# A change to a kernel

A Trainium2 kernel in raw Bass. Each change is traced through the code before it is run; then its result is given, and at the end why.

## The inputs

From the reference program:

~~~python
D_MODEL = 2048
BATCH = 1
SEQ = 256
DEPTH = 1
HEAD_DIM = 128
N_HEADS = D_MODEL // HEAD_DIM
MIX_W = N_HEADS * HEAD_DIM
A_HEADS = 3 * N_HEADS // 8
C_HEADS = N_HEADS // 4
B_HEADS = N_HEADS - A_HEADS - C_HEADS
A_W = A_HEADS * HEAD_DIM
B_W = B_HEADS * HEAD_DIM
C_W = C_HEADS * HEAD_DIM
DIL_PATTERNS = ((128, 1), (512, 4), (2048, 16))
BAND_BLK = 128
NSA_KV = 2
NSA_GROUP = B_HEADS // NSA_KV
KV_W = NSA_KV * HEAD_DIM
CMP_LEN = 32
CMP_STRIDE = 16
SLC_LEN = 64
SLC_TOPN = 8
NSA_WINDOW = 512
FORCE = 1e4
MOBA_BLK = 256
MOBA_TOPK = 3
GATHER_QBLK = 16
REL_BUCKETS = 32
REL_MAX_DIST = 1024
PEER_HEADS = 8
PEER_NKEYS = 128
PEER_EXPERTS = PEER_NKEYS * PEER_NKEYS
PEER_DQ = 256
PEER_TOPK = 16
PEER_TOKBLK = 128
PLE_DIM = 256
EPS = 1e-6
PROJ_SPLITS = (A_W, A_W, A_W, B_W, KV_W, KV_W, KV_W, KV_W, KV_W, KV_W, 3 * B_HEADS, C_W, C_W, C_W)
PROJ_COLS = sum(PROJ_SPLITS)
PROJ_BOUNDS = tuple(int(c) for c in np.cumsum(PROJ_SPLITS)[:-1])
_drawn_inputs = setup_inputs
def setup_inputs(seed: int = 0) -> dict:
    key = jax.random.key(seed)
    k = jax.random.split(key, 20)
    f32 = jnp.float32
    def nrm(kk, shape, scale):
        return jax.random.normal(kk, shape, f32) * scale
    return {
        'x': nrm(k[0], (BATCH, SEQ, D_MODEL), 1.0),
        'p': nrm(k[1], (DEPTH, BATCH, SEQ, PLE_DIM), 1.0),
        'ln_mix': 1.0 + nrm(k[2], (DEPTH, D_MODEL), 0.02),
        'w_in': nrm(k[3], (DEPTH, D_MODEL, PROJ_COLS), D_MODEL ** -0.5),
        'cmp_wk': nrm(k[4], (DEPTH, CMP_LEN, HEAD_DIM, HEAD_DIM), (CMP_LEN * HEAD_DIM) ** -0.5),
        'cmp_wv': nrm(k[5], (DEPTH, CMP_LEN, HEAD_DIM, HEAD_DIM), (CMP_LEN * HEAD_DIM) ** -0.5),
        'cmp_pos': nrm(k[6], (DEPTH, CMP_LEN, HEAD_DIM), 0.1),
        'out_norm': 1.0 + nrm(k[7], (DEPTH, MIX_W), 0.02),
        'w_out': nrm(k[8], (DEPTH, MIX_W, D_MODEL), MIX_W ** -0.5),
        'rel_bias': nrm(k[9], (REL_BUCKETS, N_HEADS), 0.5),
        'ln_ffn': 1.0 + nrm(k[10], (DEPTH, D_MODEL), 0.02),
        'peer_wq': nrm(k[11], (DEPTH, D_MODEL, PEER_HEADS * PEER_DQ), D_MODEL ** -0.5),
        'peer_keys': nrm(k[12], (DEPTH, PEER_HEADS, 2, PEER_NKEYS, PEER_DQ // 2), (PEER_DQ // 2) ** -0.5),
        'peer_u': nrm(k[13], (DEPTH, PEER_EXPERTS, D_MODEL), D_MODEL ** -0.5),
        'peer_v': nrm(k[14], (DEPTH, PEER_EXPERTS, D_MODEL), PEER_HEADS ** -0.5),
        'ln_ple': 1.0 + nrm(k[15], (DEPTH, D_MODEL), 0.02),
        'ple_gate': nrm(k[16], (DEPTH, D_MODEL, D_MODEL), D_MODEL ** -0.5),
        'ple_proj': nrm(k[17], (DEPTH, PLE_DIM, D_MODEL), PLE_DIM ** -0.5),
        'ln_final': 1.0 + nrm(k[18], (D_MODEL,), 0.02),
    }
def setup_inputs(seed=0):
    import zlib
    import numpy as np
    out = dict(_drawn_inputs(seed))
    spreads = {}
    factors = {'out_norm': 2.83, 'ln_ffn': 8.617, 'ln_ple': 64.0, 'ln_final': 8.126}
    for name, (base, spread) in spreads.items():
        noise = np.random.default_rng([zlib.crc32(name.encode()), seed]).standard_normal(out[name].shape)
        drawn = base * np.exp(spread * noise) if base else spread * noise
        out[name] = __import__('jax').numpy.asarray(drawn.astype(out[name].dtype))
    for name, factor in factors.items():
        out[name] = (out[name] * factor).astype(out[name].dtype)
    return out
~~~

## The kernel

This version passes the check below. Parts that the changes do not touch are left out, as marked.

~~~python
import math
import numpy as np
import concourse.bass as bass
from concourse import mybir
SEQ, D, HD = 256, 2048, 128
P = 128
TT = SEQ // P
KT = D // P
A_H, B_H, C_H, KV = 6, 6, 4, 2
NH = A_H + B_H + C_H
GROUP = B_H // KV
GATES = 3 * B_H
# ... lines 13 to 18 left out
EPS = 1e-6
# ... lines 20 to 28 left out
UNITS = VCC + C_H
GATE_COL = QC * P
V_GROUPS = {u // 2 for u in (*range(VA, VA + A_H), *range(VS, VS + KV), *range(VW, VW + KV), *range(VCC, VCC + C_H))}
IN_ORDER = [KC // 2, VC // 2, *range(QB // 2, KC // 2), KS // 2, VS // 2, KW // 2, VW // 2,
# ... lines 33 to 37 left out
CHUNK_K, CHUNK_C = 8, 256
# ... lines 39 to 41 left out
RING = 4
# ... lines 43 to 51 left out
TOKB = 4
# ... lines 53 to 81 left out
class Steps:
    def __init__(self, eng, sem):
        self.eng, self.sem, self.n, self.base = eng, sem, 0, 0
    def did(self, ins):
        ins.then_inc(self.sem, 1)
        self.n += 1
    def wait(self):
        self.eng.wait_ge(self.sem, self.base + self.n)
    def wait_apart(self):
        self.wait()
        self.eng.nop(nofuse=True)
    def enter(self, turn, per_turn):
        self.before, self.per_turn = self.n, per_turn
# ... lines 95 to 98 left out
def build(nc, x, p, ln_mix, w_in, cmp_wk, cmp_wv, cmp_pos, out_norm, w_out, rel_bias, ln_ffn,
          peer_keys, peer_u, ln_ple, ple_gate, ple_proj, ln_final, table, xt, gmix_in, v_gathered, v_dense, wq_packed, out):
    fp32, f32r, i32, u32 = mybir.dt.float32, mybir.dt.float32r, mybir.dt.int32, mybir.dt.uint32
    ALU, ACT, AX = mybir.AluOpType, mybir.ActivationFunctionType, mybir.AxisListType
# ... lines 103 to 113 left out
    KB = 1024
    hres = at("hres", 0, [P, TT, D])
    xn = at("xn", 16 * KB, [P, TT, D])
# ... lines 117 to 120 left out
    gain = at("gain", 32 * KB, [P, D])
    bias = at("bias", 16 * KB, [P, NH, RLEN])
    raw = [at(f"raw{r}", (40 + 8 * r) * KB, [P, CHUNK_K, CHUNK_C]) for r in range(RING)]
    whi = [at(f"whi{b}", (72 + 8 * b) * KB, [P, CHUNK_K, CHUNK_C], f32r) for b in range(2)]
    wlo = [at(f"wlo{b}", (88 + 8 * b) * KB, [P, CHUNK_K, CHUNK_C], f32r) for b in range(2)]
    xthi = at("xthi", 104 * KB, [P, KT, SEQ], f32r)
    xtlo = at("xtlo", 120 * KB, [P, KT, SEQ], f32r)
# ... lines 128 to 165 left out
    pp = at("pp", 136 * KB, [P, TT, D])
    squares = at("squares", 160 * KB, [P, TT, D])
    sig = [at(f"sig{b}", (152 + 2 * b) * KB, [P, TT * CHUNK_C]) for b in range(2)]
# ... lines 169 to 210 left out
    ssq = place("ssq", [P, TT])
    rstd = place("rstd", [P, TT])
# ... lines 213 to 225 left out
    ssqs = place("ssqs", [P, TT, D // CHUNK_C])
# ... lines 227 to 229 left out
    banks = nc.alloc_psum_tensor("banks", [P, 8, 512], fp32)
    bank = [banks[:, b, :] for b in range(8)]
    X_BANKS = [(4, 8), (0, 4)]
    iotap = bank[2][:, 0:NKEYS]
    v_blocks = [slice(sum(VCOLS[:b]), sum(VCOLS[:b + 1])) for b in range(VBLK)]
# ... lines 235 to 237 left out
    ppdram = nc.dram_tensor("p_projected", (P, TT, D), fp32, kind="Internal").ap()
    def sem(name):
        return nc.alloc_semaphore(name)
# ... lines 241 to 249 left out
    norms = ["mix", "ffn", "ple", "fin"]
    norm_sq = {n: sem(f"{n}_squared") for n in norms[:3]}
    norm_root = {n: sem(f"{n}_root") for n in norms[:3]}
    norm_done = {n: sem(f"{n}_normed") for n in norms}
# ... lines 254 to 256 left out
    stages = ["in", "out", "wq", "gate"]
    landed = [sem(f"weights_landed{r}") for r in range(RING)]
    hi_ready = {s: sem(f"{s}_whi") for s in stages if s != "wq"}
    lo_ready = {s: sem(f"{s}_wlo") for s in stages if s != "wq"}
    mm_done = {s: sem(f"{s}_products") for s in stages}
    evac = {s: sem(f"{s}_evacuated") for s in stages}
    NG = {"in": UNITS * P // CHUNK_C, "out": D // CHUNK_C, "wq": D // CHUNK_C, "gate": D // CHUNK_C}
    TURNS_BEFORE = {s: sum(NG[t] // 2 for t in stages[:n]) for n, s in enumerate(stages)}
# ... lines 265 to 273 left out
    g_sq, g_sum, g_root, g_rstd = sem("group_squares"), sem("group_sums"), sem("group_root"), sem("group_rstd")
# ... lines 275 to 282 left out
    tsl_mm, tsl_sb = [[sem(f"{n}{t}") for t in range(TT)] for n in ("slots_transposed", "slots_copied")]
    hot_dist, hot_unit = sem("hot_distances"), sem("hot_units")
    hot_ready, weighted = sem("tile0_one_hots"), sem("tile1_weighted_one_hots")
    hot2_ready = sem("tile1_one_hots")
    spread_mm, spread_sb = [[sem(f"{n}{t}") for t in range(TT)] for n in ("spread_products", "spread_copied")]
    v_landed = [sem(f"v_landed{r}") for r in range(VRING)]
    chi_ready, clo_ready, vhi_ready, vlo_ready = sem("chi_ready"), sem("clo_ready"), sem("vhi_ready"), sem("vlo_ready")
    v_hi_mm, v_lo_mm = sem("v_hi_products"), sem("v_lo_products")
    vidx_ready, v_used = sem("vidx_ready"), sem("v_rows_used")
    U_FETCHES = PEER_H * TT * TOPK // GRING
    coef_ready, pp_out, pp_in, p_in = sem("coef_ready"), sem("pp_out"), sem("pp_in"), sem("p_in")
# ... lines 294 to 299 stand in the diff
    T_BANKS = [(6, 7), (2, 5)]
    CALLS = calls()
    NC_ = len(CALLS)
    CMP_PARTS = 4
    CALL_AT = {2 * AT_GROUP[VW // 2] + 2 + c: c for c in range(3 * B_H + A_H)}
    CALL_AT |= {2 * AT_GROUP[KCC // 2 + 1] + 1 + n: 3 * B_H + A_H + n for n in range(C_H)}
    IN_CHUNKS = 2 * NG["in"]
    GATE_AT, GATE_TR_AT, CMP_AT, CMP_TR_AT = 3, 5, (12, 13, 15, 17), (18, 19)
    CMP_LOAD_AT = (8, 10, 12, 14)
    LAST_B, LAST_A = 2 * AT_GROUP[VW // 2] + 1 + 3 * B_H, 2 * AT_GROUP[VW // 2] + 1 + 3 * B_H + A_H
    SQUARE_B_AT, SUM_AT = LAST_B + 3, (LAST_B + 4, LAST_A + 3)
# ... lines 311 to 328 left out
    WIDE_TURNS = 3
    WIDE_BANKS = {"out": [(0, 1), (4, 5)], "gate": [(0, 1), (3, 4)]}
    def wide(chunk_tile):
        return chunk_tile[:, :, :].rearrange("p (a b) c -> p a (b c)", b=2)
    def group_sum(stage, g):
        n, h = divmod(g, 2)
        if n < WIDE_TURNS:
            a = WIDE_BANKS[stage][n % 2][0]
            return banks[:, a:a + TT, h * CHUNK_C:(h + 1) * CHUNK_C]
        return bank[WIDE_BANKS[stage][n % 2][h]][:, :].rearrange("p (t c) -> p t c", t=TT)
    def products_for(g):
        return RING * (g // 2 + 1) if g // 2 < WIDE_TURNS else 2 * g + 2
    def weights_of(stage):
        return {"in": w_in, "out": w_out, "gate": ple_gate}[stage]
    block = nc.Block()
    with block:
        @block.sync
        def _(sp):
            sp.dma_start(gmix[:, :], gmix_in).then_inc(gain_in, 16)
            for c in range(XP):
                sp.dma_start(xraw[:, c * XK:(c + 1) * XK, :], xt[:, c * XK:(c + 1) * XK, :]).then_inc(xt_in[c], 16)
                n, h = divmod(c, 2)
                col = IN_ORDER[n // 2] * CHUNK_C
                sp.dma_start(raw[n][:, h * XK:(h + 1) * XK, :], w_in[0, c * XK * P:(c + 1) * XK * P, col:col + CHUNK_C]
                             .rearrange("(k q) c -> q k c", q=P)).then_inc(landed[n] if h else half_in[n], 16)
            def stream(stage, ngroups, after=None, between=None):
                w = weights_of(stage)
                view = w[0].rearrange("(h k q) c -> q h k c", q=P, k=CHUNK_K)
                wide_view = w[0].rearrange("(h k q) c -> q h k c", q=P, k=CHUNK_K // 2)
                def turn(i, peeled, narrow=False):
                    for r in range(RING):
                        if not peeled:
                            sp.wait_ge(lo_ready[stage], i * RING + r - RING + 1)
                        elif after:
                            sp.wait_ge(lo_ready[after], 2 * NG[after] - RING + r + 1)
                        col = (2 * i + r // 2) * CHUNK_C
                        if stage == "gate" and not peeled:
                            sp.nop(nofuse=True)
                        if narrow:
                            sp.dma_start(raw[r][:, :, :], view[:, r % 2, :, bass.ds(col, CHUNK_C)])\
                                .then_inc(landed[r], 16)
                        else:
                            sp.dma_start(wide(raw[r]), wide_view[:, r, :, bass.ds(2 * i * CHUNK_C, 2 * CHUNK_C)])\
# ... lines 372 to 375 left out
                if stage == "gate":
                    sp.wait_ge(clo_ready, NKEYS)
                    sp.wait_ge(pp_out, 16)
                    sp.dma_start(pp[:, :, :], ppdram).then_inc(pp_in, 16)
                for i in range(1, ngroups // 2):
                    turn(i, False, narrow=i >= WIDE_TURNS)
            for n in range(IN_CHUNKS):
                g, half, r = IN_ORDER[n // 2], n % 2, n % RING
                if n >= RING:
                    sp.wait_ge(lo_ready["in"], n - RING + 1)
                col = g * CHUNK_C + (GATES if g >= QC // 2 else 0)
                rows_ = slice(half * CHUNK_K * P, (half + 1) * CHUNK_K * P)
                if n >= 2:
                    sp.dma_start(raw[r][:, :, :], w_in[0, rows_, col:col + CHUNK_C].rearrange("(k q) c -> q k c", q=P))\
# ... lines 390 to 393 left out
                if n in CMP_LOAD_AT:
                    kv, part = divmod(CMP_LOAD_AT.index(n), 2)
                    ls = slice(part * CMP_LEN // 2, (part + 1) * CMP_LEN // 2)
# ... lines 397 to 400 left out
            def x_once_more():
                sp.wait_ge(s_pv, NC_)
                for tt in range(TT):
                    sp.dma_start(hres[:, tt, :], x[0, tt * P:(tt + 1) * P, :]).then_inc(x_in, 16)
            stream("out", NG["out"], after="in", between=x_once_more)
            sp.wait_ge(s_biased, 2 * NC_)
            sp.dma_start(gain[:, :], ln_ffn[0:1, :].partition_broadcast(P)).then_inc(gain_in, 16)
# ... lines 408 to 412 left out
            for j in range(WQ_PER * NG["wq"]):
                slot = j % WQ_RING
                if j < WQ_RING:
                    sp.wait_ge(lo_ready["out"], 2 * NG["out"] - RING + j + 1)
                if j >= WQ_RING:
                    sp.wait_ge(mm_done["wq"], j - WQ_RING + 1)
                if j == WQ_RING + 2:
                    sp.wait_ge(norm_done["ffn"], 1 + 4 * TT)
                    pproj_load(1)
                sp.dma_start(wqraw[slot][:, :, :], wq_packed[:, j, :, :]).then_inc(landed[slot], 16)
            sp.wait_ge(norm_done["ffn"], 1 + 4 * TT)
            sp.wait_ge(mm_done["wq"], WQ_PER * NG["wq"])
# ... lines 425 to 432 left out
                if c >= VRING:
                    sp.wait_ge(v_lo_mm, c - VRING + 1)
                v_load(c, c)
                if c == VRING - 1:
                    sp.wait_ge(pp_sb, 8 + TT)
                    sp.wait_ge(eaten, PEER_STEPS * TOPK)
                    sp.dma_start(ppdram, pp_keep[:, :, :]).then_inc(pp_out, 16)
            with sp.Fori(1, V_TURNS) as i:
                for r in range(VBODY):
                    sp.wait_ge(v_lo_mm, VBODY * i + r - VRING + 1)
                    v_load(VBODY * i + r, r)
# ... lines 444 to 451 stand in the diff
            sp.wait_ge(out_sem, 16 * 2 * TT)
        @block.gpsimd
        def _(pool):
            pool.memset(ident[:, :], 0.0).then_inc(pool_step, 1)
            pool.memset(valid[:, :], 1.0).then_inc(pool_step, 1)
            pool.memset(ones[:, :], 1.0).then_inc(const_ready, 1)
            pool.iota(iota[:, :], [[1, NKEYS]], base=0, channel_multiplier=0,
                      allow_small_or_imprecise_dtypes=True).then_inc(const_ready, 1)
            pool.wait_ge(pool_step, 2)
            pool.affine_select(out=ident[:, :], in_=ident[:, :], compare_op=ALU.not_equal, fill=1.0, base=0,
# ... lines 462 to 471 left out
            def split_first_lo(stage):
                pool.wait_ge(hi_ready[stage], 1)
                pool.tensor_tensor(wlo[0][:, :, :], raw[0][:, :, :], whi[0][:, :, :].bitcast(fp32), ALU.subtract)\
                    .then_inc(lo_ready[stage], 1)
# ... lines 476 to 479 left out
            pool.wait_ge(evac["in"], 2)
            pool.wait_ge(small_sb, 2)
            for kv, unit in ((0, KC), (1, VC)):
                for g in range(KV):
                    a = pr[:, unit + g, :]
                    win = bass.AP(tensor=a.tensor, offset=a.offset, ap=[a.ap[0], [1, CMP_LEN], [CMP_STRIDE, NCMP]])
                    pool.tensor_tensor(xcmp[:, kv, :, g, :], win, post[:, :, None].broadcast_to([P, CMP_LEN, NCMP]),
                                       ALU.add).then_inc(xcmp_ready, 1)
# ... lines 488 to 493 left out
            pool.wait_ge(evac["in"], 4)
            pool.dma_start(bias[:, :, P:RLEN], tile1).then_inc(bias_in, 16)
            pool.wait_ge(evac["in"], 6)
            pool.dma_start(bias[:, :, 0:P], tile0).then_inc(bias_in, 16)
            first_b, first_a = SQ_UNIT[GROUPS[2][0]], SQ_UNIT[GROUPS[0][0]]
            def add_units(into, other, n):
                return pool.tensor_tensor(pr[:, into:into + n, :], pr[:, into:into + n, :], pr[:, other:other + n, :],
                                          ALU.add)
# ... lines 502 to 512 left out
            def unpack(s):
# ... lines 514 to 518 left out
                ps.did(pool.tensor_tensor(pick[:, :, :, :], bidxf[:, :, :, None].broadcast_to([P, 2, TOPK, TOPK]),
                                          iota[:, None, None, 0:TOPK].broadcast_to([P, 2, TOPK, TOPK]), ALU.subtract))
                ps.wait_apart()
                ps.did(pool.tensor_scalar(pick[:, :, :, :], pick[:, :, :, :], 0.0, None, ALU.is_equal))
                ps.wait_apart()
            def look_up():
                ps.did(pool.tensor_tensor(pick[:, :, :, :], pick[:, :, :, :],
# ... lines 526 to 544 left out
            def fetch(pairs, peeled, last=False, ring=rows):
                for b in range(2):
# ... lines 547 to 549 left out
                    for k in range(TOPK):
# ... lines 551 to 554 left out
                        dst = ring[slot]
# ... lines 556 to 566 left out
            pool.wait_ge(mm_done["out"], 2 * NG["out"])
# ... lines 568 to 573 left out
            pool.wait_ge(mm_done["wq"], WQ_PER * NG["wq"])
# ... lines 575 to 583 left out
            def v_fetch(i, half, first=False, last=False):
                idx, count = vidx[half], VBODY // 2
                c0 = VBODY * i + half * count
                pool.wait_ge(vidx_ready, 2 * i + half + 1)
# ... lines 588 to 601 left out
            def weigh_hots(i, m):
# ... lines 603 to 605 left out
                pool.tensor_tensor(hot2[1][m][:, :, :], hot2[1][m][:, :, :],
                                   tsl[1][:, 2, bass.ds(TOKB * q, TOKB)][:, :, None].broadcast_to([P, TOKB, NKEYS]),
                                   ALU.mult).then_inc(weighted, 1)
# ... lines 609 to 626 left out
            for g in range(NG["gate"] - 1):
                pool.wait_ge(ple_added, g + 1)
                cols = slice(g * CHUNK_C, (g + 1) * CHUNK_C)
                pool.tensor_tensor(xn[:, :, cols], hres[:, :, cols],
                                   gain[:, None, cols].broadcast_to([P, TT, CHUNK_C]), ALU.mult).then_inc(gained, 1)
        @block.scalar
        def _(act):
# ... lines 634 to 638 left out
            def half_high(c):
# ... lines 640 to 642 left out
                act.copy(whi[n][:, ks, :], raw[n][:, ks, :]).then_inc(hi_ready["in"] if h else half_hi, 1)
            def split_hi(stage, turn, r, peeled):
                act.wait_ge(landed[r], 16 * (TURNS_BEFORE[stage] + turn + 1))
                if not (peeled and r < 2):
                    act.wait_ge(mm_done[stage], RING * turn + r - 1)
                act.copy(whi[r % 2][:, :, :], raw[r][:, :, :]).then_inc(hi_ready[stage], 1)
# ... lines 649 to 681 left out
            def root_x():
                act.wait_ge(norm_root["mix"], 1)
                act.activation(rstdb[:, :], rstdb[:, :], ACT.Sqrt).then_inc(norm_root["mix"], 1)
# ... lines 685 to 687 left out
            def take(n):
                g, acc = IN_ORDER[n], bank[n % 2]
                act.wait_ge(mm_done["in"], 2 * n + 2)
                act.wait_ge(evac["in"], n)
# ... lines 692 to 696 left out
                last.then_inc(evac["in"], 1)
            def exps(c):
# ... lines 699 to 703 left out
                for tt, cols in ((0, slice(0, w0)), (1, slice(w0, w))):
                    act.activation(pb[c % 3][:, cols], sc[c % 2][:, cols], ACT.Exp, bias=negmax[c % 2][:, tt:tt + 1],
                                   accum_out=zsum[c % 2][:, tt:tt + 1]).then_inc(s_prob, 1)
# ... lines 707 to 721 left out
            def group_root(n):
                m = Y_ORDER.index(n)
                act.wait_ge(g_root, m + 1)
                act.activation(orms[:, n, :], orms[:, n, :], ACT.Sqrt).then_inc(g_rstd, 1)
            def y_high(n):
# ... lines 727 to 729 left out
                act.copy(xthi[:, a:b, :], heads(n, Q_UNIT)).then_inc(y_hi, 1)
            for j in range(IN_CHUNKS + 1):
# ... lines 732 to 740 left out
                if j + 2 == IN_CHUNKS:
                    act.wait_ge(mm_done["in"], IN_CHUNKS - 1)
                    split_hi("out", 0, 0, True)
                if j == GATE_AT:
                    act.wait_ge(gate_scaled, 1)
                    act.activation(gatest[:, :], gatest[:, :], ACT.Sigmoid).then_inc(gate_sig, 1)
# ... lines 747 to 758 left out
            act.wait_ge(mm_done["in"], IN_CHUNKS)
# ... lines 760 to 764 left out
            def rows_hi(g):
                act.wait_ge(tr_done["ffn"], g + 1)
                for u in range(2):
                    k = 2 * g + u
                    act.activation(xf[:, k, :], bank[2 + g % 2][:, u * SEQ:(u + 1) * SEQ], ACT.Copy,
                                   scale=gaint[:, 0, k:k + 1]).then_inc(tr_hi["ffn"], 1)
            def row_squares(g):
                act.wait_ge(evac["out"], g + 1)
# ... lines 773 to 775 left out
                for tt in range(TT):
                    act.activation(fsq[g % 4][:, tt, :], hres[:, tt, cols], ACT.Square,
                                   accum_out=ssqs[:, tt, g:g + 1]).then_inc(norm_sq["ffn"], 1)
# ... lines 779 to 796 left out
            def take_queries(g):
                act.wait_ge(mm_done["wq"], WQ_PER * (g + 1))
                if g >= 4:
                    act.wait_ge(sc_mm, g - 3)
                act.copy(qt[:, g % 4, :, :], bank[g % 2][:, :].rearrange("p (u t) -> p u t", u=2)).then_inc(evac["wq"], 1)
            def take_scores(g):
                act.wait_ge(sc_mm, g + 1)
                for tt in range(TT):
                    act.activation(scores[:, tt * PEER_H + g, :, :],
                                   bank[2 + g % 2][:, 2 * tt * NKEYS:2 * (tt + 1) * NKEYS].rearrange("p (c k) -> p c k", c=2),
                                   ACT.Copy, scale=rstd[:, tt:tt + 1]).then_inc(sc_sb, 1)
# ... lines 808 to 818 left out
            def copy_x(tt):
                act.copy(xps[tt][:, :], xn[:, tt, :]).then_inc(x_copied, 1)
            def copy_first_x():
                act.wait_ge(kt_sb, 4)
                act.wait_ge(norm_done["ffn"], 1 + 4)
# ... lines 824 to 831 left out
            act.activation(rstd[:, :], ssq[:, :], ACT.Sqrt).then_inc(norm_root["ffn"], 1)
            act.wait_ge(norm_done["ffn"], 1)
            take_queries(0)
            act.wait_ge(sc_mm, 1)
            act.activation(s1[:, :, :], bank[2][:, 0:2 * NKEYS].rearrange("p (c k) -> p c k", c=2),
                           ACT.Copy, scale=rstd[:, 0:1]).then_inc(s1_ready, 1)
# ... lines 838 to 870 left out
            act.wait_ge(norm_done["ffn"], 1 + 4 * TT)
# ... lines 872 to 879 left out
            def tile0_hots(q, m, peeled):
# ... lines 881 to 893 left out
                for a in range(TOKB):
                    act.activation(h[1][:, a, :], h[1][:, a, :], ACT.Copy,
                                   scale=tsl[0][:, 2, bass.ds(TOKB * q + a, 1)]).then_inc(hot_ready, 1)
# ... lines 897 to 944 left out
            for r in range(2):
                split_hi("gate", 0, r, True)
            act.wait_ge(small_sb, 3)
            for n, blk in enumerate(T_BLOCKS):
                for j in range(2):
                    act.wait_ge(tr_done["ple"], 2 * n + j + 1)
                    for u in range(2):
                        k = 4 * blk + 2 * j + u
                        act.activation(xthi[:, k, :], bank[T_BANKS[n % 2][j]][:, u * SEQ:(u + 1) * SEQ], ACT.Copy,
                                       scale=gaint[:, 1, k:k + 1]).then_inc(tr_hi["ple"], 1)
            act.wait_ge(v_used, TT * SLOTS)
            act.wait_ge(sums_added, TT * VBLK)
            for tt in range(TT):
                act.activation(squares[:, tt, :], hres[:, tt, :], ACT.Square, accum_out=ssq[:, tt:tt + 1])\
                    .then_inc(norm_sq["ple"], 1)
            act.wait_ge(norm_root["ple"], 1)
            act.activation(rstd[:, :], ssq[:, :], ACT.Sqrt).then_inc(norm_root["ple"], 1)
            act.wait_ge(norm_done["ple"], 1)
            def group_squares(group):
                cols = bass.ds(group * CHUNK_C, CHUNK_C)
                for tt in range(TT):
                    act.activation(squares[:, tt, cols], hres[:, tt, cols], ACT.Square,
                                   accum_out=ssqs[:, tt, bass.ds(group, 1)]).then_inc(ple_sq, 1)
            def sigmoid_out(group, parity):
                act.wait_ge(mm_done["gate"], products_for(group))
                first = isinstance(group, int) and group == 0
                if not first:
                    act.wait_ge(ple_added, group)
                for tt in range(TT):
                    cols = slice(tt * CHUNK_C, (tt + 1) * CHUNK_C)
                    act.activation(sig[parity][:, cols], group_sum("gate", group)[:, tt, :], ACT.Sigmoid, scale=rstd[:, tt:tt + 1])\
                        .then_inc(evac["gate"], 1)
                if not first:
                    group_squares(group - 1)
            for j in range(2, 2 * NG["gate"]):
                split_hi("gate", j // RING, j % RING, j < RING)
                if j >= 5 and j % RING in (1, 2):
# ... lines 982 to 996 stand in the diff
            st = Steps(dve, dve_step)
            def norm_piece(name, b):
                tt, cols = b // 4, slice(b % 4 * 512, (b % 4 + 1) * 512)
                dve.scalar_tensor_tensor(out=xn[:, tt, cols], in0=hres[:, tt, cols], scalar=rstd[:, tt:tt + 1],
                                         in1=gain[:, cols], op0=ALU.mult, op1=ALU.mult).then_inc(norm_done[name], 1)
            def take_lo(c):
                dve.wait_ge(tr_hi["mix"], c + 1)
                for k in range(c * XK, (c + 1) * XK):
                    last = dve.scalar_tensor_tensor(out=xtlo[:, k, :], in0=xraw[:, k, :], scalar=gmix[:, k:k + 1],
                                                    in1=xthi[:, k, :].bitcast(fp32), op0=ALU.mult, op1=ALU.subtract)
                last.then_inc(tr_lo["mix"], 1)
            def half_low(c):
                n, h = divmod(c, 2)
                dve.wait_ge(hi_ready["in"] if h else half_hi, n + 1)
                ks = slice(h * XK, (h + 1) * XK)
                dve.tensor_tensor(wlo[n][:, ks, :], raw[n][:, ks, :], whi[n][:, ks, :].bitcast(fp32), ALU.subtract)\
                    .then_inc(lo_ready["in"] if h else half_lo, 1)
# ... lines 1014 to 1017 left out
            def add_squares():
                for c in range(XP):
                    dve.wait_ge(norm_sq["mix"], c + 1)
                    a, b = xsq[:, c * XK:c * XK + XK // 2, :], xsq[:, c * XK + XK // 2:(c + 1) * XK, :]
                    st.did(dve.tensor_tensor(xpart[:, c, :, :], a, b, ALU.add))
                for n in (2, 1):
                    st.wait()
                    st.did(dve.tensor_tensor(xpart[:, 0:n, :, :], xpart[:, 0:n, :, :], xpart[:, n:2 * n, :, :], ALU.add))
                st.wait()
                dve.tensor_tensor(xpart[:, 0, 0, :], xpart[:, 0, 0, :], xpart[:, 0, 1, :], ALU.add).then_inc(xt_part, 1)
            def root_x():
                dve.wait_ge(xt_ss, 1)
                dve.tensor_scalar(rstdb[:, :], bank[5][:, 0:SEQ], 1.0 / D, EPS, ALU.mult, ALU.add)\
                    .then_inc(norm_root["mix"], 1)
                dve.wait_ge(norm_root["mix"], 2)
                dve.reciprocal(rstdb[:, :], rstdb[:, :]).then_inc(norm_done["mix"], 1)
                dve.wait_ge(norm_done["mix"], 1)
            def take_scaled(n):
                g, acc = IN_ORDER[n], bank[n % 2]
                dve.wait_ge(mm_done["in"], 2 * n + 2)
                if n:
                    dve.wait_ge(evac["in"], n)
                if n == AT_GROUP[QA // 2]:
                    dve.wait_ge(cmp_mm, 1)
                dve.tensor_tensor(pr[:, 2 * g:2 * g + 2, :], acc[:, :].rearrange("p (u t) -> p u t", u=2),
                                  rstdb[:, None, :].broadcast_to([P, 2, SEQ]), ALU.mult).then_inc(evac["in"], 1)
# ... lines 1044 to 1054 left out
            def in_lo(n):
                dve.wait_ge(hi_ready["in"], n + 1)
                dve.tensor_tensor(wlo[n % 2][:, :, :], raw[n % RING][:, :, :], whi[n % 2][:, :, :].bitcast(fp32),
                                  ALU.subtract).then_inc(lo_ready["in"], 1)
            def biased(c):
# ... lines 1060 to 1063 left out
                if kind == "full":
                    w, w0 = RLEN, P
                    spans = [(slice(0, RLEN), bias[:, bh, :])]
                else:
                    w, w0 = NCMP0 + NCMP, NCMP0
                    spans = [(slice(0, w0), bias[:, bh, CMP_LEN - 1:P:CMP_STRIDE]),
                             (slice(w0, w), bias[:, bh, P + CMP_LEN - 1:RLEN:CMP_STRIDE])]
# ... lines 1071 to 1073 left out
                st.wait()
# ... lines 1075 to 1077 left out
            def normalise(c):
                _, _, _, _, _, kind, gate, _, _ = CALLS[c]
# ... lines 1080 to 1082 left out
                st.wait()
                if gate is not None:
                    st.did(dve.tensor_tensor(r[:, :], r[:, :], gates[:, :, gate], ALU.mult))
                    st.wait()
                if kind == "cmp":
                    st.did(dve.tensor_tensor(r[:, 0:1], r[:, 0:1], valid[:, :], ALU.mult))
                    st.wait()
# ... lines 1090 to 1101 left out
            def scale_heads(n):
                st.wait()
                for h in range(*GROUPS[n]):
                    o = pr[:, Q_UNIT[h], :]
                    dve.scalar_tensor_tensor(out=o, in0=o, scalar=ongt[:, h:h + 1], in1=orms[:, n, :],
                                             op0=ALU.mult, op1=ALU.mult).then_inc(y_ready, 1)
            def y_both(n):
                a, b = GROUPS[n]
                dve.wait_ge(mm_done["in"], IN_CHUNKS)
                dve.wait_ge(y_ready, sum(GROUPS[k][1] - GROUPS[k][0] for k in Y_ORDER[:Y_ORDER.index(n) + 1]))
                st.did(dve.tensor_copy(xthi[:, a:b, :], heads(n, Q_UNIT)))
                st.wait()
# ... lines 1114 to 1120 left out
            def out_lo(j):
                dve.wait_ge(hi_ready["out"], j + 1)
                dve.tensor_tensor(wlo[j % 2][:, :, :], raw[j % RING][:, :, :], whi[j % 2][:, :, :].bitcast(fp32),
                                  ALU.subtract).then_inc(lo_ready["out"], 1)
            dve.wait_ge(const_ready, 4)
            for j in range(IN_CHUNKS):
# ... lines 1127 to 1140 left out
                if j == GATE_AT:
# ... lines 1142 to 1145 left out
                    dve.tensor_copy(rstd[:, :], bank[5][:, SEQ:SEQ + TT * P:P]).then_inc(rstd_tr, 1)
# ... lines 1147 to 1183 left out
            def add_mixer(group, parity):
                dve.wait_ge(mm_done["out"], products_for(group))
# ... lines 1186 to 1188 left out
                dve.tensor_tensor(hres[:, :, cols], hres[:, :, cols],
                                  group_sum("out", group), ALU.add).then_inc(evac["out"], 1)
# ... lines 1191 to 1236 left out
            def split_pairs(s):
                st.wait()
# ... lines 1239 to 1249 left out
            def coefficients(s, b):
                dve.wait_ge(gate_exp, s + 1)
                st.did(dve.reciprocal(gsum[b][:, :], gsum[b][:, :]))
                st.wait()
# ... lines 1254 to 1257 left out
            def peer_step(turn, b, tt, first=False, last=False, ring=rows):
                s = 2 * turn + b
                for k in range(TOPK):
                    dve.wait_ge(fetched[k % GRING], (s * (TOPK // GRING) + k // GRING + 1) * 16)
                    r = ring[k % GRING]
                    dve.scalar_tensor_tensor(out=r[:, :], in0=r[:, :], scalar=1.0, in1=xps[tt][:, :], op0=ALU.mult,
                                             op1=ALU.mult, accum_out=dots[b][:, k:k + 1]).then_inc(eaten, 1)
# ... lines 1265 to 1281 left out
            def name_first_experts():
# ... lines 1283 to 1288 left out
                st.wait()
                st.did(dve.tensor_tensor(pick[:, :, :, :], pick[:, :, :, :],
                                         topf[:, :, None, :].broadcast_to([P, 2, TOPK, TOPK]), ALU.mult))
                st.wait()
                st.did(dve.tensor_reduce(picked[:, :, :], pick[:, :, :, :], AX.X, ALU.add))
                st.wait()
                st.did(dve.scalar_tensor_tensor(out=bidxf[:, 1, :], in0=picked[:, 0, :], scalar=float(NKEYS),
                                                in1=picked[:, 1, :], op0=ALU.mult, op1=ALU.add))
                st.wait()
# ... lines 1298 to 1300 left out
                st.wait()
                dve.wait_ge(routed, 1)
            STEP_WORK = ROUTE_STEPS + 1
            dve.wait_ge(norm_sq["ffn"], TT * NG["out"])
            st.did(dve.tensor_reduce(ssq[:, :], ssqs[:, :, :], AX.X, ALU.add))
            st.wait()
            dve.tensor_scalar(ssq[:, :], ssq[:, :], 1.0 / D, EPS, ALU.mult, ALU.add).then_inc(norm_root["ffn"], 1)
            dve.wait_ge(norm_root["ffn"], 2)
            dve.reciprocal(rstd[:, :], rstd[:, :]).then_inc(norm_done["ffn"], 1)
            dve.wait_ge(norm_done["ffn"], 1)
# ... lines 1311 to 1343 left out
            st.wait()
# ... lines 1345 to 1351 left out
            def use_v_row(i, r, tt, peeled):
# ... lines 1353 to 1356 left out
                dve.scalar_tensor_tensor(out=hres[:, tt, 0:VGATH], in0=vrow[n % VROWS][:, :],
                                         scalar=slot_coef[:, bass.ds(VBODY * i + r + tt * SLOTS, 1)],
                                         in1=hres[:, tt, 0:VGATH], op0=ALU.mult, op1=ALU.add).then_inc(v_used, 1)
# ... lines 1360 to 1376 left out
            for b in range(VBLK):
                for tt in range(TT):
                    dve.wait_ge(v_final, TT * b + tt + 1)
                    cols = hres[:, tt, VGATH + v_blocks[b].start:VGATH + v_blocks[b].stop]
                    dve.tensor_tensor(cols, cols, bank[tt * VBLK + VBLK - 1 - b][:, 0:VCOLS[b]], ALU.add)\
                        .then_inc(sums_added, 1)
            dve.wait_ge(small_sb, 3)
            for n, blk in enumerate(T_BLOCKS):
                for j in range(2):
                    for u in range(2):
                        k = 4 * blk + 2 * j + u
                        dve.wait_ge(tr_hi["ple"], 4 * n + 2 * j + 2)
                        dve.scalar_tensor_tensor(out=xtlo[:, k, :], in0=bank[T_BANKS[n % 2][j]][:, u * SEQ:(u + 1) * SEQ],
                                                 scalar=gaint[:, 1, k:k + 1], in1=xthi[:, k, :].bitcast(fp32),
                                                 op0=ALU.mult, op1=ALU.subtract).then_inc(tr_lo["ple"], 1)
            def ple_root():
                dve.wait_ge(norm_sq["ple"], TT)
                dve.tensor_scalar(ssq[:, :], ssq[:, :], 1.0 / D, EPS, ALU.mult, ALU.add).then_inc(norm_root["ple"], 1)
                dve.wait_ge(norm_root["ple"], 2)
                dve.reciprocal(rstd[:, :], rstd[:, :]).then_inc(norm_done["ple"], 1)
            def add_ple(group, parity):
                dve.wait_ge(evac["gate"], TT * group + TT)
                cols = bass.ds(group * CHUNK_C, CHUNK_C)
                g = sig[parity][:, :].rearrange("p (t c) -> p t c", t=TT)
                st.did(dve.tensor_tensor(g, g, pp[:, :, cols], ALU.mult))
                st.wait()
                dve.tensor_tensor(hres[:, :, cols], hres[:, :, cols], g, ALU.add).then_inc(ple_added, 1)
            def run_gate():
                stage = "gate"
                def split_lo(i, r):
                    dve.wait_ge(hi_ready[stage], RING * i + r + 1)
                    dve.tensor_tensor(wlo[r % 2][:, :, :], raw[r][:, :, :], whi[r % 2][:, :, :].bitcast(fp32),
                                      ALU.subtract).then_inc(lo_ready[stage], 1)
                dve.wait_ge(lo_ready[stage], 1)
                split_lo(0, 1)
                ple_root()
                split_lo(0, 2)
                split_lo(0, 3)
                for j in range(RING, 2 * NG[stage]):
                    split_lo(j // RING, j % RING)
                    if j % RING in (1, 2):
# ... lines 1418 to 1440 stand in the diff
                pe.wait_ge(lo_ready[stage], RING * i + r + 1)
                if stage == "gate" and i == 0 and r == RING // 2:
                    pe.wait_ge(tr_lo["ple"], KT)
                if r == 0 and i >= 2:
                    pe.wait_ge(evac[stage], 2 * (i - 1) * (TT if stage == "gate" else 1))
                hi, lo = wide(whi[r % 2]), wide(wlo[r % 2])
                for k in range(CHUNK_K // 2):
                    kk = r * CHUNK_K // 2 + k
                    for u in range(TT):
                        cols = slice(u * P, (u + 1) * P)
                        dst = bank[WIDE_BANKS[stage][i % 2][u]][:, :]
                        parts = [(xthi[:, kk, cols], hi[:, k, :]), (xthi[:, kk, cols], lo[:, k, :]),
                                 (xtlo[:, kk, cols], hi[:, k, :])]
                        for n, (a, b) in enumerate(parts):
                            last = pe.matmul(dst, a, b, start=kk == 0 and n == 0, stop=kk == KT - 1 and n == 2)
                last.then_inc(mm_done[stage], 1)
            def chunk(stage, i, r):
                acc = bank[WIDE_BANKS[stage][i % 2][r // 2]]
                pe.wait_ge(lo_ready[stage], RING * i + r + 1)
                if r == 0:
                    pe.wait_ge(evac[stage], 2 * (i - 1) * (TT if stage == "gate" else 1))
                for k in range(CHUNK_K):
                    kk = r % 2 * CHUNK_K + k
                    for u in range(2):
                        cols = slice(u * P, (u + 1) * P)
                        start = r % 2 == 0 and k == 0 and u == 0
                        stop = r % 2 == 1 and k == CHUNK_K - 1
                        hi, lo = whi[r % 2], wlo[r % 2]
                        dst = acc[:, u * SEQ:(u + 1) * SEQ]
                        parts = [(xthi[:, kk, cols], hi[:, k, :]), (xthi[:, kk, cols], lo[:, k, :]),
                                 (xtlo[:, kk, cols], hi[:, k, :])]
                        for n, (a, b) in enumerate(parts):
                            last = pe.matmul(dst, a, b, start=start and n == 0, stop=stop and n == 2,
                                             skip_group_check=True)
                last.then_inc(mm_done[stage], 1)
# ... lines 1476 to 1478 left out
            def turn_rstd():
                pe.wait_ge(norm_done["mix"], 1)
# ... lines 1481 to 1491 left out
            def in_chunk(j):
                n, half = j // 2, j % 2
                g, acc, hi, lo = IN_ORDER[n], bank[n % 2], whi[j % 2], wlo[j % 2]
                if j < 2:
                    pe.wait_ge(half_lo, j + 1)
                else:
                    pe.wait_ge(lo_ready["in"], j + 1)
                if half == 0 and n >= 2:
                    pe.wait_ge(evac["in"], n - 1)
                for k in range(CHUNK_K):
                    kk = half * CHUNK_K + k
                    if j < 2 and k % XK == 0:
                        pe.wait_ge(tr_lo["mix"], kk // XK + 1)
                    if j < 2 and k == XK:
                        pe.wait_ge(lo_ready["in"], j + 1)
                    if j == 2 and k == XK:
                        sum_squares()
                    for u in range(2):
                        cols = slice(u * P, (u + 1) * P)
                        if g in V_GROUPS:
                            parts = [(xthi[:, kk, cols], hi[:, k, :]), (xthi[:, kk, cols], lo[:, k, :]),
                                     (xtlo[:, kk, cols], hi[:, k, :])]
# ... lines 1514 to 1520 left out
                last.then_inc(mm_done["in"], 1)
# ... lines 1522 to 1558 left out
            def projected(*units):
                pe.wait_ge(evac["in"], max(AT_GROUP[u // 2] for u in units) + 1)
# ... lines 1561 to 1573 left out
            def score(c):
# ... lines 1575 to 1577 left out
                dst = bank[2 + c % 2]
# ... lines 1579 to 1590 left out
            def transpose_probs(c):
# ... lines 1592 to 1595 left out
                dst, pr_ = bank[4], pb[c % 3]
# ... lines 1597 to 1603 left out
            def values(c):
# ... lines 1605 to 1613 left out
                dst, pt = bank[6 + n % 2], pts[c % 2]
                if kind == "full":
                    pe.matmul(dst[:, 0:SEQ], pr[:, v, 0:P], pt[:, 0:SEQ], start=first, stop=False,
                              skip_group_check=True)
                    last = pe.matmul(dst[:, P:SEQ], pr[:, v, P:SEQ], pt[:, SEQ:RLEN], start=False, stop=final,
                                     skip_group_check=True)
                else:
                    pe.matmul(dst[:, 0:P], vcm[0:NCMP0, v, :], pt[0:NCMP0, 0:P], start=False, stop=False,
                              skip_group_check=True)
                    last = pe.matmul(dst[:, P:SEQ], vcm[0:NCMP, v, :], pt[0:NCMP, P:SEQ], start=False, stop=final,
                                     skip_group_check=True)
# ... lines 1625 to 1655 left out
            pe.wait_ge(evac["in"], NG["in"])
            pe.wait_ge(y_lo, 1)
            def transpose_rows(g):
                pe.wait_ge(evac["out"], g + 1)
# ... lines 1660 to 1687 left out
            def key_scores(g):
                pe.wait_ge(evac["wq"], g + 1)
# ... lines 1690 to 1699 left out
            for g in range(NG["wq"]):
                acc = bank[g % 2]
                for r in range(WQ_PER):
                    slot = (WQ_PER * g + r) % WQ_RING
                    pe.wait_ge(landed[slot], 16 * (TURNS_BEFORE["wq"] + g // 2 + 1))
                    if g == 0 and r == 0:
                        pe.wait_ge(evac["out"], NG["out"])
                    if g >= 2 and r == 0:
                        pe.wait_ge(evac["wq"], g - 1)
# ... lines 1709 to 1717 left out
                    last.then_inc(mm_done["wq"], 1)
# ... lines 1719 to 1763 left out
            def v_products(i, r, first=False):
                c = VBODY * i + r
                pe.wait_ge(vhi_ready, c + 1)
                for x in (chi[r % 2], clo[r % 2]):
                    if x is clo[r % 2]:
                        pe.wait_ge(clo_ready, c + 1)
                    for tt in range(TT):
                        for b in range(VBLK):
                            dst, cols = v_block(tt, b)
                            last = pe.matmul(dst, x[:, tt, :], vhi[r % 2][:, cols], start=first and x is chi[0],
                                             stop=False, skip_group_check=True)
                last.then_inc(v_hi_mm, 1)
                pe.wait_ge(vlo_ready, c + 1)
                for tt in range(TT):
                    for b in range(VBLK):
                        dst, cols = v_block(tt, b)
                        last = pe.matmul(dst, chi[r % 2][:, tt, :], vlo[r % VRING][:, cols], start=False, stop=False,
                                         skip_group_check=True)
# ... lines 1782 to 1794 left out
            for b in range(VBLK):
                for tt in range(TT):
                    dst, cols = v_block(tt, b)
                    for n, (x, v) in enumerate(((chi, vhi[r % 2]), (clo, vhi[r % 2]), (chi, vlo[r % VRING]))):
                        last = pe.matmul(dst, x[r % 2][:, tt, :], v[:, cols], start=False, stop=n == 2,
                                         skip_group_check=True)
                    last.then_inc(v_final, 1)
            for n, blk in enumerate(T_BLOCKS):
# ... lines 1803 to 1806 left out
                if n >= 2:
                    pe.wait_ge(tr_lo["ple"], 4 * (n - 1))
                for j in range(2):
                    for u in range(2):
                        k = 4 * blk + 2 * j + u
                        for tt in range(TT):
                            last = pe.transpose(bank[T_BANKS[n % 2][j]][:, u * SEQ + tt * P:u * SEQ + (tt + 1) * P],
                                                hres[:, tt, k * P:(k + 1) * P], ident[:, :])
                    last.then_inc(tr_done["ple"], 1)
            pe.wait_ge(sums_added, TT * VBLK)
            pe.wait_ge(tr_lo["ple"], KT // 2)
# ... lines 1818 to 1825 stand in the diff
    import concourse.bacc as bacc
    from concourse.bass_utils import run_bass_kernel_spmd as run
    nc = bacc.Bacc("TRN2", target_bir_lowering=False, num_devices=1)
    arrays, args = {}, []
    for name in NAMES:
        a = np.ascontiguousarray(inputs[name])
        arrays[f"{name}_dram"] = a
        args.append(nc.dram_tensor(f"{name}_dram", a.shape, mybir.dt.from_np(a.dtype), kind="ExternalInput").ap())
    arrays["table_dram"] = bias_table()
    args.append(nc.dram_tensor("table_dram", arrays["table_dram"].shape, mybir.dt.float32, kind="ExternalInput").ap())
    wq = inputs["peer_wq"][0].reshape(WQ_PER, WQ_K, P, PEER_H, CHUNK_C).transpose(2, 3, 0, 1, 4)\
        .reshape(P, PEER_H * WQ_PER, WQ_K, CHUNK_C)
# ... lines 1838 to 1844 left out
    args.append(nc.dram_tensor("out_dram", (1, SEQ, D), mybir.dt.float32, kind="ExternalOutput").ap())
# ... lines 1846 to 1848 left out
~~~

## The check

Each version is built for the chip and then run in the instruction-level simulator with its race detector on. The run must end, and the outputs must be finite and agree with the reference within bounds. A version can fail by a data race, a semaphore race, a deadlock, NaN or inf, wrong values, a read of memory that it has not written, or a refusal by the build. The simulator fills memory that was never written with NaN and refuses most reads of bytes that still belong to an earlier tile.

## Change 1, to the kernel above

~~~diff
--- before.py
+++ after.py
@@ -294,6 +294,7 @@
     pt2_mm, pt2_sb, pp_mm, pp_sb = sem("p_transposed"), sem("p_copied"), sem("pp_mm"), sem("pp_sb")
     ple_added, out_sem = sem("ple_added"), sem("out_written")
     fin_root, v_final, sums_added = sem("final_root"), sem("v_last_products"), sem("v_sums_added")
+    sqrt_done = sem("final_root_taken")
     ple_sq, gained, fin_done = sem("ple_squares"), sem("gain_applied"), [sem(f"final_half{h}") for h in range(2)]
     T_BLOCKS = (0, 1, 2, 3)
     FIRST_OVER_HOTS = (5, 6, 7)
@@ -444,8 +445,8 @@
             sp.wait_ge(clo_ready, NKEYS - VRING)
             stream("gate", NG["gate"])
             sp.dma_start(gain[:, :], ln_final[None, :].partition_broadcast(P)).then_inc(gain_in, 16)
-            for half in range(2):
-                for tt in range(TT):
+            for tt in range(TT):
+                for half in range(2):
                     cols = slice(half * D // 2, (half + 1) * D // 2)
                     sp.wait_ge(fin_done[half], (tt + 1) * (half + 1))
                     sp.dma_start(out[0, tt * P:(tt + 1) * P, cols], xn[:, tt, cols]).then_inc(out_sem, 16)
@@ -982,15 +983,22 @@
                     g = 2 * (j // RING - 1) + j % RING - 1
                     sigmoid_out(g, g % 2)
             sigmoid_out(NG["gate"] - 2, 0)
-            sigmoid_out(NG["gate"] - 1, 1)
+            last_g = NG["gate"] - 1
+            act.wait_ge(ple_added, last_g)
+            for tt in range(TT):
+                act.wait_ge(mm_done["gate"], 2 * NG["gate"] + tt)
+                cols = slice(tt * CHUNK_C, (tt + 1) * CHUNK_C)
+                act.activation(sig[1][:, cols], group_sum("gate", last_g)[:, tt, :], ACT.Sigmoid, scale=rstd[:, tt:tt + 1])\
+                    .then_inc(evac["gate"], 1)
+                if tt == 0:
+                    group_squares(last_g - 1)
             act.activation(zsum[0][:, 0:1], ones[:, 0:1], ACT.Sqrt)
-            act.wait_ge(ple_added, NG["gate"])
-            group_squares(NG["gate"] - 1)
-            act.wait_ge(fin_root, 1)
-            act.activation(rstd[:, :], ssq[:, :], ACT.Sqrt).then_inc(fin_root, 1)
-            act.wait_ge(norm_done["fin"], 1)
+            for tt in range(TT):
+                act.wait_ge(fin_root, tt + 1)
+                act.activation(rstd[:, tt:tt + 1], ssq[:, tt:tt + 1], ACT.Sqrt).then_inc(sqrt_done, 1)
             act.wait_ge(gained, NG["gate"] - 1)
             for tt in range(TT):
+                act.wait_ge(norm_done["fin"], tt + 1)
                 act.mul(xn[:, tt, 0:D // 2], xn[:, tt, 0:D // 2], rstd[:, tt:tt + 1]).then_inc(fin_done[0], 1)
         @block.vector
         def _(dve):
@@ -1418,23 +1426,42 @@
                         g = 2 * (j // RING - 1) + j % RING - 1
                         add_ple(g, g % 2)
                 add_ple(NG[stage] - 2, 0)
-                add_ple(NG[stage] - 1, 1)
             dve.wait_ge(pp_in, 16)
             run_gate()
-            dve.wait_ge(ple_sq, TT * NG["gate"])
-            st.did(dve.tensor_reduce(ssq[:, :], ssqs[:, :, :], AX.X, ALU.add))
-            st.wait()
-            dve.tensor_scalar(ssq[:, :], ssq[:, :], 1.0 / D, EPS, ALU.mult, ALU.add).then_inc(fin_root, 1)
-            dve.wait_ge(fin_root, 2)
-            dve.reciprocal(rstd[:, :], rstd[:, :]).then_inc(norm_done["fin"], 1)
-            dve.wait_ge(norm_done["fin"], 1)
-            dve.wait_ge(gained, NG["gate"] - 1)
-            for tt in range(TT):
-                early, late = slice(D // 2, D - CHUNK_C), slice(D - CHUNK_C, D)
-                dve.scalar_tensor_tensor(out=xn[:, tt, late], in0=hres[:, tt, late], scalar=rstd[:, tt:tt + 1],
-                                         in1=gain[:, late], op0=ALU.mult, op1=ALU.mult).then_inc(fin_done[1], 1)
+            last_g = NG["gate"] - 1
+            tail = slice(last_g * CHUNK_C, D)
+            def last_ple(tt):
+                dve.wait_ge(evac["gate"], TT * last_g + tt + 1)
+                g = sig[1][:, tt * CHUNK_C:(tt + 1) * CHUNK_C]
+                st.did(dve.tensor_tensor(g, g, pp[:, tt, tail], ALU.mult))
+                st.wait()
+                st.did(dve.tensor_tensor(hres[:, tt, tail], hres[:, tt, tail], g, ALU.add))
+                st.wait()
+                st.did(dve.scalar_tensor_tensor(out=squares[:, tt, tail], in0=hres[:, tt, tail], scalar=1.0,
+                                                in1=hres[:, tt, tail], op0=ALU.mult, op1=ALU.mult,
+                                                accum_out=ssqs[:, tt, last_g:last_g + 1]))
+            def mean_square(tt):
+                st.wait()
+                st.did(dve.tensor_reduce(ssq[:, tt:tt + 1], ssqs[:, tt, :], AX.X, ALU.add))
+                st.wait()
+                dve.tensor_scalar(ssq[:, tt:tt + 1], ssq[:, tt:tt + 1], 1.0 / D, EPS, ALU.mult, ALU.add).then_inc(fin_root, 1)
+            def scale_rows(tt):
+                dve.wait_ge(sqrt_done, tt + 1)
+                dve.reciprocal(rstd[:, tt:tt + 1], rstd[:, tt:tt + 1]).then_inc(norm_done["fin"], 1)
+                dve.wait_ge(norm_done["fin"], tt + 1)
+                early = slice(D // 2, D - CHUNK_C)
+                dve.scalar_tensor_tensor(out=xn[:, tt, tail], in0=hres[:, tt, tail], scalar=rstd[:, tt:tt + 1],
+                                         in1=gain[:, tail], op0=ALU.mult, op1=ALU.mult).then_inc(fin_done[1], 1)
                 dve.tensor_scalar(xn[:, tt, early], xn[:, tt, early], rstd[:, tt:tt + 1], None, ALU.mult)\
                     .then_inc(fin_done[1], 1)
+            last_ple(0)
+            dve.wait_ge(ple_sq, TT * last_g)
+            mean_square(0)
+            last_ple(1)
+            mean_square(1)
+            dve.wait_ge(gained, last_g)
+            for tt in range(TT):
+                scale_rows(tt)
         @block.tensor
         def _(pe):
             def wide_chunk(stage, i, r):
@@ -1818,8 +1845,17 @@
             for i in range(WIDE_TURNS):
                 for r in range(RING):
                     wide_chunk("gate", i, r)
-            for r in range(RING):
+            for r in range(RING - 1):
                 chunk("gate", WIDE_TURNS, r)
+            pe.wait_ge(lo_ready["gate"], 2 * NG["gate"])
+            for u in range(TT):
+                cols = slice(u * P, (u + 1) * P)
+                dst = bank[WIDE_BANKS["gate"][WIDE_TURNS % 2][1]][:, u * SEQ:(u + 1) * SEQ]
+                for k in range(CHUNK_K):
+                    for a, b in ((xthi, whi), (xthi, wlo), (xtlo, whi)):
+                        last = pe.matmul(dst, a[:, CHUNK_K + k, cols], b[1][:, k, :], start=False,
+                                         stop=k == CHUNK_K - 1 and a is xtlo, skip_group_check=True)
+                last.then_inc(mm_done["gate"], 1)
 NAMES = ["x", "p", "ln_mix", "w_in", "cmp_wk", "cmp_wv", "cmp_pos", "out_norm", "w_out", "rel_bias", "ln_ffn",
          "peer_keys", "peer_u", "ln_ple", "ple_gate", "ple_proj", "ln_final"]
 def kernel(**inputs):
~~~

### Trace

1. The diff in order.
   - New semaphore `sqrt_done`.
   - SP output loop: now tt outer, half inner, with the same wait expression `fin_done[half] >= (tt + 1) * (half + 1)`.
   - ScalarE: the last sigmoid is split per tt with waits on `mm_done["gate"]` at 16 and 17; `group_squares(6)` sits after tt 0; group 7 squares leave ScalarE; per-tt Sqrt increments `sqrt_done`; each `act.mul` waits `norm_done["fin"]`.
   - VectorE: `add_ple(7)` is replaced by `last_ple(tt)`, which also squares; `mean_square` and `scale_rows` work per tt.
   - TensorE: the last gate chunk is ordered u outer, with one increment per u.

2. TensorE counts. NG["gate"] = 2048/256 = 8. Three wide turns give 12 increments and `chunk` r = 0..2 gives 15. The new loop gives 16 after u=0 and 17 after u=1. ScalarE waits 2*8+tt = 16, 17, which match.
   - Old `chunk` at r=3 used `acc = bank[WIDE_BANKS["gate"][3 % 2][3 // 2]]`, bank 4; the new `dst` is WIDE_BANKS["gate"][1][1] = bank 4, columns u*256.
   - Old kk = 8 + k; new `CHUNK_K + k`. The buffers `whi[1]`, `wlo[1]` equal r % 2 = 1. The wait of 16 equals 4*3+3+1 = 16.
   - For r=3, start was False, so both halves accumulate onto the bits set by chunk r=2. Stop was also given per u. The u=0 region stops before u=1 does, and `skip_group_check=True` is present.
   - `a is xtlo` compares handles with themselves, so it is true only for the third pair. Slicing `whi[1][:, k, :]` matches the old operand.

3. Does ScalarE reading bank 4 while TensorE writes it collide? After increment 16, ScalarE waits for `ple_added >= 7` and then `mm_done["gate"] >= 16`, and issues the Sigmoid for tt=0 on `group_sum("gate", 7)[:, 0, :]`. Here n, h = 3, 1; n is not below 3, so the AP is bank 4, columns 0:256, all 128 partitions.
   - TensorE meanwhile issues the 24 matmuls of u=1 into bank 4, columns 256:512, all partitions. Nothing in the loop makes u=1 wait for `evac["gate"]`.
   - The Trainium skill's PSUM page states that TensorE writing and ScalarE reading one bank and quadrant at once raises PSUM_COLLISION, disjoint columns included. The increment on the last u=0 matmul orders only the u=0 products before the read.
   - Could `ple_added >= 7` always arrive after u=1 finishes? It comes from VectorE's `add_ple(6)`, which depends on ScalarE's sigmoid of group 6, itself gated by `mm_done` at 2*6+2 = 14. That chain has no edge from u=1's completion. It may already be satisfied while chunks 14 and 15 run.

4. Is the pair ordered in the other direction? For a safe overlap, either u=1 waits for `evac["gate"]` 15, or ScalarE waits for 17 before tt=0. ScalarE's wait for 17 stands after the tt=0 loop body, too late. The other engines' waits (`dve.wait_ge(evac["gate"], 15)`) do not reach TensorE. Thus the pair has no order at all.
   - Does older code allow the same overlap? The group 6 sum is in bank 3 and group 7 in bank 4: `products_for(6)` = 14 and r=2,3 write bank 4. In wide turns, `products_for` gives RING*(turn+1), so the whole turn is done before either of its banks is read, and the next turn uses the other pair. The old version kept every read bank separate from the written bank. The reuse wait, `evac` >= 2*(3-1)*2 = 8 at turn 3, covers turn 1. This separation is what the hunk breaks.

5. VectorE counts. `evac["gate"]` is 14 after seven groups; `last_ple(0)` waits 2*7+0+1 = 15 and `last_ple(1)` waits 16. ScalarE produces 15, then `group_squares(6)`, then 16.
   - `ple_sq`: groups 0 to 5 were squared in `sigmoid_out(1..6)`, group 6 after tt=0, total 14 = TT*7. Group 6's hres is final by `ple_added >= 7`.
   - Group 7 squares land in `ssqs[:, tt, 7]`, VectorE's own write, followed by `st.wait()` in `mean_square`. The output `squares[:, tt, tail]` is disjoint in columns from ScalarE's group 6 write.

6. Does `squares` at 160 KB, 16 KB long, overlap `sig` or `pp`? `pp` takes 136 to 152 KB, `sig` 152 to 156 KB, so no. `squares` tail previously was written by ScalarE's full row squares before `norm_done["ple"]`. VectorE reached `ple_root` by waiting `norm_sq["ple"] >= 2`, so that write is ordered.

7. Root chain. `fin_root` has only VectorE increments, 1 and 2; ScalarE waits 1 then 2. `sqrt_done` goes 1, 2 and VectorE waits tt+1.
   - Rewriting `rstd[:, 0:1]` needs the sigmoid readers of tt=0 finished: `fin_root` 1 follows `last_ple(0)`, after evac 15. For `rstd[:, 1:2]` evac 16 precedes. ScalarE itself has issued both sigmoids; evac 15 also implies its older increments through VectorE's waits.
   - `norm_done["fin"]` reaches 1 and 2, and act waits tt+1. ScalarE's Sqrt for tt=1 waits `fin_root` 2, which VectorE raises before `scale_rows`, so no cycle.

8. SP order. `fin_done[0]` waits 1, 2 and `fin_done[1]` waits 2, 4. VectorE gives two per tt. For tt=0, half 1 needs both slices of xn row 0 beyond column 1024, which is what arrives. The total of four DMAs keeps 16*2*TT. The counts close.
   - Pool's loop waits `ple_added` up to 7, and group 7 is no longer counted; only 7 is asked for by anyone.
   - `xn` early columns come from Pool and `gained >= 7` precedes both users.
   - The gain_in wait for the final gain is in left-out lines; VectorE reads `gain[:, tail]` after Pool's products as before.

9. Ranking. Values, counts and waits all resolve to the right numbers, so a deadlock or wrong arithmetic is not indicated. The remaining fault is the ScalarE read of bank 4, columns 0:256, beside TensorE's u=1 writes to bank 4. ScalarE becomes eligible as soon as the u=0 products finish, exactly when 24 more matmuls are starting, so a detector that works by bank should meet it first. If the detector went by bytes only, the version would run clean. The forecast is a PSUM bank conflict, classed with data races.

Verdict before the run: it fails with a data race (chance of passing: 13 in 100).

### Result

The version failed with a data race.

~~~text
PsumBankConflict: PSUM bank conflict (core 0): Activation READ(banks) and the earlier PE WRITE(banks) both use PSUM bank 4, partitions 0-31, and nothing orders them: the earlier instruction is PE instruction #6536 and engine Activation is only synchronized with PE instructions through #6517.
Prior Instruction I-11944 :  PE Matmult out=[dt.float32@banks_set+2304:[[4096, 128], [1, 256]]] in=[dt.float32r@whi1_62_set+1536:[[2048, 128], [1, 256]], dt.float32r@xthi_65_set+3712:[[4096, 128], [1, 128]]] start_tensor_calc=False stop_tensor_calc=False tile_size=(128, 128) tile_position=(0, 0) 
Current Instruction I-4660 : ACT Activation wait:S[gate_products]>=16 out=[dt.float32@sig1_148_set:[[512, 128], [1, 256]]] in=[dt.float32@banks_set+2048:[[4096, 128], [1, 256]], 0, dt.float32@rstd_185_set:[[2, 128], [1, 1]], 0] func=ActivationFunctionType.Sigmoid  update:S[gate_evacuated]++1
~~~

## Trying a fix

Step 3 found this. The Activation waiting for `gate_products` 16 reads bank 4 from 2048; PE #6536, at 2304, is the nineteenth u=1 product after the synchronized #6517. The halves need separate banks from r=2 onward; bank 5 keeps the overlap, while waiting for 17 would remove it.

~~~diff
--- before.py
+++ after.py
@@ -330,4 +330,5 @@
     WIDE_TURNS = 3
     WIDE_BANKS = {"out": [(0, 1), (4, 5)], "gate": [(0, 1), (3, 4)]}
+    last_gate = [bank[4][:, 0:SEQ], bank[5][:, 0:SEQ]]
     def wide(chunk_tile):
         return chunk_tile[:, :, :].rearrange("p (a b) c -> p a (b c)", b=2)
@@ -989,5 +990,5 @@
                 act.wait_ge(mm_done["gate"], 2 * NG["gate"] + tt)
                 cols = slice(tt * CHUNK_C, (tt + 1) * CHUNK_C)
-                act.activation(sig[1][:, cols], group_sum("gate", last_g)[:, tt, :], ACT.Sigmoid, scale=rstd[:, tt:tt + 1])\
+                act.activation(sig[1][:, cols], last_gate[tt], ACT.Sigmoid, scale=rstd[:, tt:tt + 1])\
                     .then_inc(evac["gate"], 1)
                 if tt == 0:
@@ -1491,8 +1492,9 @@
                     for u in range(2):
                         cols = slice(u * P, (u + 1) * P)
-                        start = r % 2 == 0 and k == 0 and u == 0
+                        apart = stage == "gate" and r // 2 == 1
+                        start = r % 2 == 0 and k == 0 and (u == 0 or apart)
                         stop = r % 2 == 1 and k == CHUNK_K - 1
                         hi, lo = whi[r % 2], wlo[r % 2]
-                        dst = acc[:, u * SEQ:(u + 1) * SEQ]
+                        dst = last_gate[u] if apart else acc[:, u * SEQ:(u + 1) * SEQ]
                         parts = [(xthi[:, kk, cols], hi[:, k, :]), (xthi[:, kk, cols], lo[:, k, :]),
                                  (xtlo[:, kk, cols], hi[:, k, :])]
@@ -1851,5 +1853,5 @@
             for u in range(TT):
                 cols = slice(u * P, (u + 1) * P)
-                dst = bank[WIDE_BANKS["gate"][WIDE_TURNS % 2][1]][:, u * SEQ:(u + 1) * SEQ]
+                dst = last_gate[u]
                 for k in range(CHUNK_K):
                     for a, b in ((xthi, whi), (xthi, wlo), (xtlo, whi)):
~~~

Bank 4 receives no write after increment 16, and bank 5 is read only after 17. Bank 5's transpose readers finished before TensorE's `tr_lo["ple"]` wait for `KT` in turn 0. Each half now starts its own group at r=2, and r=3 adds to it. All counts stay. The remaining risk is a second race in the split tail that the first error hid; the printed waits appear to order it. Chance of passing: 87 in 100.

The patched version passed the check.

The run confirms that separate banks for the two halves clear the conflict and that the hidden race the forecast weighed did not appear; the patched version was not run on a chip. The patch cures the fault and keeps the overlap of the tt=0 sigmoid with the u=1 products. It gives up only bank 5 during the last turn. The `start` and bank hunks were tested together, none alone.

## Why change 1 failed

The deciding rule, from the message and the Trainium skill's PSUM page, is ordering by bank and quadrant, not by bytes. The page measured a TensorE write beside a ScalarE read as `PSUM_COLLISION`, disjoint columns included, so a chip would be harmed when the accesses overlap. Before the change, group 7 was read only after `products_for(7)` = 16, when both halves of its bank were finished.

The trace in hindsight. Steps 3 and 4 decided it: the wait at 16 orders only the u=0 products, and no edge relates the u=1 writes to the read. The message confirms that pair and settles step 9's doubt whether the detector goes by bytes.

Step 8 is false in "only 7 is asked for by anyone": Pool waits for `ple_added` 1 to 7 and ScalarE for lower values too; 7 is the largest. Its conclusion stands. Step 4 is false in offering two waits as the only ways to "a safe overlap": either wait orders the pair and so removes the overlap, and the patch shows that separate banks are what keeps it. These recounted numbers hold: 16 and 17, 24 matmuls, `evac["gate"]` 14 to 16, `ple_sq` 14, `fin_done[1]` 2 and 4.

Step 8 left the wait for the final gain to left-out lines. The trace named no second fault, and the patched version passes with the root and output chains unchanged.

To carry over. When a change releases part of a PSUM result early, check whether TensorE's remaining matmuls write the bank and quadrant that the early reader reads, with nothing to order the two; disjoint columns do not separate them.
